# A change to a kernel

A Trainium2 kernel in raw Bass. Each change is traced through the code before it is run; then its result is given, and at the end why.

## The inputs

From the reference program:

~~~python
D_MODEL = 1024
BATCH = 1
SEQ = 512
DEPTH = 2
DEC_BATCH = 8
DEC_SEQ = 1
PAST_LEN = 2048
PAGE_SIZE = 128
N_MIXERS = 2
N_MLA_LAYERS = (DEPTH + 1) // 2
N_POOL_LAYERS = DEPTH // 2
EPS = 1e-6
N_HEADS = 8
QK_NOPE_DIM = 128
QK_ROPE_DIM = 64
V_HEAD_DIM = 128
Q_LORA_RANK = 384
KV_LORA_RANK = 256
CACHE_ROW = KV_LORA_RANK + QK_ROPE_DIM
ROPE_THETA = 10000.0
ATTN_SCALE = (QK_NOPE_DIM + QK_ROPE_DIM) ** -0.5
Q_BLOCK = 128
POOL_WINDOWS = (2, 4, 8, 16)
POOL_GROUPS = len(POOL_WINDOWS)
POOL_GROUP_DIM = D_MODEL // POOL_GROUPS
POOL_STATE_LEN = max(POOL_WINDOWS) - 1
PEER_HEADS = 8
PEER_N_KEYS = 128
PEER_N_EXPERTS = PEER_N_KEYS * PEER_N_KEYS
PEER_TOPK = 16
PEER_QUERY_DIM = 256
PEER_HALF = PEER_QUERY_DIM // 2
PEER_BLOCK = 128
PAGE_POOL_NUM = 5
PAGE_POOL_DEN = 4
kernel_name = 'hybrid_mla_pool_peer_adaln_step'
~~~

The reference program's inputs, by name, type and shape:

~~~text
x_prompt: float32 [1, 512, 1024]
x_sample: float32 [8, 1, 1024]
c_prompt: float32 [1, 1024]
c_sample: float32 [8, 1024]
cache_mla: float32 [1, 160, 128, 320]
state_pool: float32 [1, 8, 15, 1024]
page_table: int32 [8, 16]
norm_mix: float32 [2, 1024]
norm_ffn: float32 [2, 1024]
w_ada: float32 [2, 1024, 6144]
b_ada: float32 [2, 6144]
w_mla_in: float32 [1, 1024, 704]
g_q_lat: float32 [1, 384]
g_kv_lat: float32 [1, 256]
w_uq: float32 [1, 384, 1536]
w_uk: float32 [1, 256, 8, 128]
w_uv: float32 [1, 256, 8, 128]
g_qn_nope: float32 [1, 128]
g_qn_rope: float32 [1, 64]
g_kn_nope: float32 [1, 128]
g_kn_rope: float32 [1, 64]
w_mla_out: float32 [1, 1024, 1024]
w_pool: float32 [1, 4, 256, 256]
pool_scale: float32 [1, 1024]
w_peer_q: float32 [2, 1024, 2048]
peer_subkeys: float32 [2, 8, 2, 128, 128]
peer_u: float32 [2, 16384, 1024]
peer_v: float32 [2, 16384, 1024]
~~~

## The kernel

This version passes the check below. Parts that the changes do not touch are left out, as marked.

~~~python
from contextlib import ExitStack
import numpy as np
import concourse.bass as bass
from concourse import mybir
F32 = mybir.dt.float32
U32 = mybir.dt.uint32
I32 = mybir.dt.int32
ALU = mybir.AluOpType
ACT = mybir.ActivationFunctionType
AX_X = mybir.AxisListType.X
P = 128
D = 1024
DC = D // P
SEQ = 512
NT = SEQ // P
NS = 8
NC = NS + 1
# ... lines 18 to 20 left out
DEPTH = 2
EPS = 1e-6
NH = 8
NOPE, ROPE, VD = 128, 64, 128
QH = NOPE + ROPE
QL, KL = 384, 256
# ... lines 27 to 33 left out
PH = 8
# ... lines 35 to 46 left out
ADA = 6 * D
# ... lines 48 to 79 left out
def decoder_step(nc, T, O):
    ctx = ExitStack()
    with ctx:
# ... lines 83 to 85 left out
        def sem(name):
            if name not in sems:
                sems[name] = ctx.enter_context(nc.semaphore(name))
            return sems[name]
        ada_rows = nc.dram_tensor("ada_rows", (DEPTH, NC, ADA), F32, kind="Internal").ap()
        W = 12240
        x_tok = sb("x_tok", [P, NT + 1, D])
        big = sb("big", [P, 16384])
# ... lines 94 to 102 left out
        ones = sb("ones", [P, P])
# ... lines 104 to 121 left out
        w_ukT = region(big, NH * KL, 16384).rearrange("p (h n) -> p h n", h=NH)
# ... lines 123 to 168 left out
        mod_ffn = region(work, 3 * D, W).rearrange("p (m n) -> p m n", m=3)
        h_keep = region(work, D, W)
        gain = h_keep
# ... lines 172 to 212 left out
        mod_pool = big[:, pos[0]:pos[0] + 3 * D].rearrange("p (m n) -> p m n", m=3)
        gain_pool = big[:, pos[0] + 3 * D:pos[0] + 4 * D]
# ... lines 215 to 240 left out
        pb = [ctx.enter_context(nc.psum_tensor(f"bank{i}", [P, 512], F32)) for i in range(8)]
# ... lines 242 to 247 left out
        for i_, n_ in enumerate(order):
# ... lines 249 to 258 left out
        def head_turn(q, h):
            return (8 * h - 12 if h else -20, 54 + 9 * h, opens[2] + 19 + 12 * h, opens[4] + 19 + 12 * h)[q]
# ... lines 261 to 268 left out
        for n_ in (S0, S1):
# ... lines 270 to 275 left out
        mix_at = {4: opens[2], 6: opens[4]}
        ybank = lambda i: pb[4:6]
        busy = set(range(41, 46))
        for n_ in range(1, S0):
            busy |= set(range(opens[n_] - 2, opens[n_] + 1))
        for n_ in mix_at:
            busy |= set(range(mix_at[n_] + 3, mix_at[n_] + 14))
        page_turn, tail = {}, {}
        t_ = 2
        for r_ in range(NS):
            for g_ in range(NPG):
                while t_ in busy or t_ + 1 in busy:
                    t_ += 1
                page_turn[t_] = (r_, g_)
                t_ += 2
            tail[r_] = t_
# ... lines 292 to 297 stand in the diff
            return sum(1 for k in page_turn if k < t)
        def scores_till(t):
            return sum(1 for q in range(NT) for h in range(PH) if head_turn(q, h) - 3 < t)
        def choices_till(t):
            return sum(1 for k in ranks if ranks[k][2] == 3 and ranks[k][0] < S0 and k + 1 < t)
        def hiddens_till(t):
            return sum(1 for n in norm_turn if norm_turn[n] + 1 < t)
        mla_order = [NT] + list(range(NT))
        class Turns:
            def __init__(self, eng, own):
                self.eng, self.own, self.n, self.given = eng, own, {}, {}
            def next(self, name, unit=1, times=1):
                self.n[name] = self.n.get(name, 0) + unit * times
                self.eng.wait_ge(sem(name), self.n[name])
            def done(self, ins, name=None):
                name = name or self.own
                self.given[name] = self.given.get(name, 0) + 1
                ins.then_inc(sem(name), 1)
                self.eng.wait_ge(sem(name), self.given[name])
            def mark(self, ins, name):
# ... lines 318 to 326 stand in the diff
        def _(sp):
            w = Turns(sp, "sp")
            def ld(dst, src, name):
                sp.dma_start(dst, src).then_inc(sem(name), 16)
            ld(small[:, :], T["small"], "consts_in")
            ld(hbuf[:, 0, 0:DC * NC].rearrange("p (c n) -> p c n", c=DC), T["cT"].rearrange("(c p) n -> p c n", p=P), "c_in")
            def mods(dst, l, first, who, n, norm, gain_=hT):
                for m, k in ((0, 1), (1, 0), (2, 2)):
                    cols = slice((first + k) * D, (first + k + 1) * D)
                    src = ada_rows[l, NC - 1, cols].partition_broadcast(n) if who == "prompt" else ada_rows[l, 0:NS, cols]
                    ld(dst[0:n, m, :], src, "mods_in")
                ld(gain_[0:n, :], norm.partition_broadcast(n), "mods_in")
# ... lines 339 to 341 left out
            def ada_slices(a, b):
                for n in range(a, b):
                    u, c = divmod(n, NSLICE)
                    l, k = divmod(u, 4)
                    if n >= ADA_SLOTS:
                        sp.wait_ge(sem("ada_used"), n - ADA_SLOTS + 1)
                    cols = slice(k * UNIT, (k + 1) * UNIT)
                    if c < DC:
                        ld(ada_slot[n % ADA_SLOTS], T["w_ada"][l, c * P:(c + 1) * P, cols], f"ada_w_in{n % ADA_SLOTS}")
                    else:
                        ld(ada_slot[n % ADA_SLOTS][0:1, :], T["b_ada"][l:l + 1, cols], f"ada_w_in{n % ADA_SLOTS}")
            def ada_stored(units):
                for k in range(2):
                    sp.wait_ge(sem(f"ada_out{k}"), 16 * 4 * units // 2)
# ... lines 356 to 362 stand in the diff
                ld(x_tok[:, t, :], T["x_prompt"][0, t * P:(t + 1) * P, :], "x_in")
            ada_slices(ADA_SLOTS, NSLICE + 5)
            load_mix_w(0)
            ada_slices(NSLICE + 5, 2 * NSLICE)
            load_mix_w(1)
            ada_stored(2)
            mods(mod_mix, 0, 0, "prompt", P, T["norm_mix"][0])
# ... lines 370 to 376 stand in the diff
            w.next("h_ready")
            o = 0
            for a, size in (("g_q_lat", QL), ("g_kv_lat", KL), ("g_kn_rope", ROPE), ("g_qn_nope", NOPE), ("g_qn_rope", ROPE), ("g_kn_nope", NOPE)):
                ld(gain_all[:, o:o + size], T[a][0].partition_broadcast(P), "gains_in")
                o += size
            ld(rot[:, :, :], T["rot"].rearrange("p (t a b) -> p t a b", t=NT + 1, a=2)[:, NT], "rot_in")
            ld(rots, T["rot"].rearrange("p (t a b) -> p t a b", t=NT + 1, a=2)[:, 0:NT], "rot_in")
            ada_slices(2 * NSLICE + ADA_SLOTS, UNITS * NSLICE)
            for i, t in enumerate(mla_order):
# ... lines 386 to 391 left out
                if i == 2:
                    w.next("own_ready")
                    ld(own_dram, tiny[0:NS, 40:48], "own_out")
                    sp.wait_ge(sem("qkT_ps"), 2)
                    sp.wait_ge(sem("ada_used"), UNITS * NSLICE)
                    ada_stored(UNITS)
                    ld(w_out, T["w_mla_out"][0].rearrange("(c p) n -> p c n", p=P), "out_w_in")
                if i == NT:
                    sp.wait_ge(sem("hT_ps"), NT + 1)
# ... lines 401 to 404 left out
            sp.wait_ge(sem("z_ps"), NT + 1)
            ld(gain_first, T["norm_ffn"][0].partition_broadcast(P), "first_in")
            load_head(0, 0, 0)
            sp.wait_ge(sem("first_set"), 1)
# ... lines 409 to 420 left out
            def turn(t):
                for q in range(NT):
                    for h in range(PH):
                        i = q * PH + h
                        if h >= 2 and t == head_turn(q, h - 2) - 2:
                            sp.wait_ge(sem("sco_ps"), i - 1)
                            load_head(q // 2, i, h)
                        if q and h < 2 and t == (40, opens[2] + 8, opens[4] + 8)[q - 1] + h:
                            sp.wait_ge(sem("sco_ps"), q * PH)
                            if q >= 2:
                                sp.wait_ge(sem("mix_w_free"), q - 1)
                            load_head(q // 2, i, h)
                for n in (S0, S1):
                    for h in range(PH):
                        i = NT * PH + (n - S0) * PH + h
                        if t == smp_open[n] + 2 + 3 * h:
                            if h >= 2:
                                sp.wait_ge(sem("smp_sco_ps"), (n - S0) * PH + h - 1)
                            elif n == S0:
                                sp.wait_ge(sem("smp_out_ps"), 5)
                            else:
                                sp.wait_ge(sem("mix_w_free"), 3)
                            load_head(layer_of(n), i, h)
                for r in range(1, NS):
                    if t == tail[r - 1] + 4:
                        sp.wait_ge(sem("ctx_ps"), r)
                        load_pages(r)
                if t == AHEAD:
                    sp.wait_ge(sem("o_ps"), 2 * NT)
                    load_head(0, 1, 1)
                if t == -5:
                    sp.wait_ge(sem("x_mixed"), NT)
                    ld(pages, T["page_table"].rearrange("(a s) g -> a (s g)", a=1), "table_in")
                    mods(mod_ffn, 0, 3, "prompt", P, T["norm_ffn"][0], gain)
                    sp.wait_ge(sem("rows_out"), 16 * (NT + 1))
                    sp.wait_ge(sem("own_out"), 16)
                    ld(s_own, own_dram.rearrange("(a s) h -> a (s h)", a=1), "own_in")
                    w.next("smp_clear")
                    w.next("table_in", 16)
                    load_pages(0)
                    ld(O["pst_s"][0, :, 0:STATE - 1, :], T["state_pool"][0, :, 1:STATE, :], "state_out")
                if t == 47:
# ... lines 463 to 479 stand in the diff
                    ld(w_uv_late, T["w_uv"][0].rearrange("(c p) h d -> p c (h d)", p=P), "smp_w_in0")
                    ld(mod_row[0:NS, 2, :], ada_rows[0, 0:NS, 2 * D:3 * D], "smp_gate_in")
                for i in range(4):
                    if t == out_turn - 2 + 2 * i:
                        if i:
                            sp.wait_ge(sem("smp_out_ps"), i)
                        ld(w_out_late[i], T["w_mla_out"][0, 2 * i * VD:2 * (i + 1) * VD].rearrange("(h p) n -> p h n", p=P), f"smp_w_in{(i + 1) % 2}")
                for n in mix_at:
                    if t == mix_at[n] - 2:
                        sp.wait_ge(sem("sco_ps"), n // 2 * PH)
# ... lines 490 to 496 stand in the diff
                if t == smp_open[S0] - 2:
                    sp.wait_ge(sem("smp_added"), 1)
                    sample_rows(0, 3, T["norm_ffn"][0])
                if t == opens[6] + 40:
                    sp.wait_ge(sem("smp_sco_ps"), PH)
                    pooling_weights()
                    ld(pool_gain_s[0:NS], T["pool_scale"][0].partition_broadcast(NS), "gain_s_in")
                    ld(state[0:NS * STATE], T["state_pool"].rearrange("l b r d -> (l b r) d"), "state_in")
                if t == opens[7] + 1:
                    sp.wait_ge(sem("x_routed"), 8)
                    sample_rows(1, 0, T["norm_mix"][1])
                if t == opens[7] + 4:
                    sp.wait_ge(sem("h_mix"), 5)
                    ld(O["pst_s"][0, :, STATE - 1, :], hid_s[0:NS, :], "pst_out")
                if t == opens[7] + 9:
                    sp.wait_ge(sem("x_pooled"), NT + 1)
                    sample_rows(1, 3, T["norm_ffn"][1])
                for n in (4, 5, 6, 7):
                    if t == opens[order[order.index(n) + 1]] + 1:
                        sp.wait_ge(sem("x_routed"), order.index(n) + 1)
# ... lines 517 to 519 left out
            sp.wait_ge(sem("x_routed"), len(order))
            ld(O["y_s"].rearrange("b s d -> (b s) d"), x_tok[0:NS, NT, :], "y_out")
            sp.wait_ge(sem("state_out"), 16)
            sp.wait_ge(sem("pst_out"), 32)
            sp.wait_ge(sem("y_out"), 16 * (NT + 1))
        @block.tensor
        def _(pe):
            w = Turns(pe, "pe")
            mm = pe.matmul
# ... lines 529 to 532 left out
            def ada_slices(count):
                for _ in range(count):
# ... lines 535 to 538 left out
                    if c == 0 and u >= 3:
                        pe.wait_ge(sem("ada_row"), u)
# ... lines 541 to 544 left out
                    last.then_inc(sem("ada_used"), 1)
# ... lines 546 to 560 left out
            def latents(i):
# ... lines 562 to 565 left out
                if i >= 2:
                    pe.wait_ge(sem("value_out"), i - 1)
                if i == 0:
                    pe.wait_ge(sem("ada_row"), 2)
# ... lines 570 to 580 left out
            def project(i):
# ... lines 582 to 591 left out
                if i == 2:
                    pe.wait_ge(sem("value_out"), 1)
                for c in range(QLC):
                    pe.transpose(zq[:, c * n:(c + 1) * n], z_of(t)[0:n, c * P:(c + 1) * P], ident[0:n, 0:n])
                for c in range(KLC):
                    pe.transpose(zk[:, c * n:(c + 1) * n], rows[0:n, t, c * P:(c + 1) * P], ident[0:n, 0:n])
                pe.transpose(zk[0:ROPE, KLC * n:KLC * n + n], rows[0:n, t, KL:ROW], ident[0:n, 0:n])\
                    .then_inc(sem("zT_ps"), 1)
# ... lines 600 to 607 stand in the diff
                ada_point()
                for b in range(2):
                    for c in range(KLC):
                        last = mm(pb[b][0:n, :], latT[:, c, 0:n], w_uk[:, c, b * 512:(b + 1) * 512], start=(c == 0), stop=(c == KLC - 1))
                last.then_inc(sem("qk_ps"), 1)
                if t < NT:
                    if t >= 2:
                        pe.wait_ge(sem("x_mixed"), t - 1)
                    for b, bank in enumerate(value_bank(t)):
                        for c in range(KLC):
                            last = mm(bank[:, :], latT[:, c, :], w_uv[:, c, b * 512:(b + 1) * 512], start=(c == 0), stop=(c == KLC - 1))
                    last.then_inc(sem("value_ps"), 1)
                ada_point()
            def turn_heads(i):
# ... lines 622 to 624 left out
                if i == 1:
                    pe.wait_ge(sem("z_ready"), 3)
                    pe.wait_ge(sem("value_out"), 1)
# ... lines 628 to 633 left out
            def sample_absorb():
# ... lines 635 to 638 left out
                pe.wait_ge(sem("value_out"), 2)
# ... lines 640 to 650 left out
            def attend(t):
# ... lines 652 to 654 left out
                if t == 0:
                    pe.wait_ge(sem("qa_ready"), 1)
                    pe.wait_ge(sem("ada_row"), UNITS)
# ... lines 658 to 668 left out
                def head_out(h):
                    w.next("pT_ready")
                    if h == 0:
                        pe.wait_ge(sem("z_ready"), min(t + 4, NT + 1))
                        pe.wait_ge(sem("value_ready"), t + 1)
                        pe.wait_ge(sem("value_out"), min(t + 2, NT))
# ... lines 675 to 737 left out
            def project_half(r, g, half):
                no = r * NPG + g
                if no:
                    pe.wait_ge(sem(f"k_squares{half}"), no)
# ... lines 742 to 745 left out
                last.then_inc(sem(f"kk_ps{half}"), 1)
# ... lines 747 to 749 left out
            def spread_max2(r):
                pe.wait_ge(sem("max_diag"), r + 1)
                mm(pb[6][:, P:P + NH], ones[0:NH, :], tiny[0:NH, 16:16 + NH], start=True, stop=True).then_inc(sem("maxb_ps"), 1)
# ... lines 753 to 759 left out
            def context_cols(r):
                pe.wait_ge(sem("ctx_norm"), r + 1)
                pe.sem_inc(sem("wait_done"), 1)
# ... lines 763 to 765 left out
            def sample_heads():
                pe.wait_ge(sem("ctx_ready"), NS)
                pe.wait_ge(sem("smp_w_in0"), 16)
# ... lines 769 to 783 left out
            def pool(n):
                s = n == S1
                w.next("h_ready")
                if n in (4, 6):
                    pe.wait_ge(sem("k_squares1"), pages_till(mix_at[n] + 3))
# ... lines 789 to 794 left out
                for c in range(DC):
                    ch = slice(c * P, (c + 1) * P)
                    if s:
                        out = pb[2][:, c * NS:(c + 1) * NS]
                        mm(out, state[0:NS * STATE, ch], bd[0:NS * STATE, 3, c // 2, 0:NS], start=True, stop=False)
                        last = mm(out, hb[0:NS, ch], bd[0:NS, 3, c // 2, NS:2 * NS], start=False, stop=True)
                    else:
                        out = pb[2 + c // 4][:, c % 4 * P:(c % 4 + 1) * P]
                        if n > 4:
                            mm(out, (h_keep if n == 6 else hid[(n - 1) % 4])[:, ch], bd[:, 2, c // 2, :], start=True, stop=False)
                        last = mm(out, hb[:, ch], bd[:, min(n - 4, 1), c // 2, :], start=(n == 4), stop=True)
                last.then_inc(sem("dT_ps"), 1)
# ... lines 807 to 812 stand in the diff
                    for a in range(2):
                        c = 2 * g + a
                        last = mm(pb[g // 2][0:m, g % 2 * GD:(g % 2 + 1) * GD], dT[:, c * m:(c + 1) * m], w_pool[:, c, :],
                                  start=(a == 0), stop=(a == 1))
                last.then_inc(sem("map_ps"), 1)
                if n % 2:
                    w.mark(pe.transpose(pb[2][0:1, 0:1], ident[0:1, 0:1], ident[0:1, 0:1]), "mix_w_free")
# ... lines 820 to 833 left out
            def queries(q, h, side):
                i = q * PH + h
                if side == 0:
                    pe.wait_ge(sem(f"wk_in{i % 2}"), 16 * (i // 2 + 1))
                    if h == 0:
# ... lines 839 to 844 stand in the diff
                if side:
                    last.then_inc(sem("qT_ps"), 1)
            def key_scores(q, h):
                i = q * PH + h
# ... lines 849 to 854 stand in the diff
                    for side in range(2):
                        last = mm(pb[1][:, (2 * a + side) * NK:(2 * a + side + 1) * NK], qT[:, side * 2 * P + a * P:side * 2 * P + (a + 1) * P],
                                  wk[i % 2][:, DC * 2 * NK + side * NK:DC * 2 * NK + (side + 1) * NK], start=True, stop=True, skip_group_check=True)
                last.then_inc(sem("sco_ps"), 1)
            def sample_queries(n, h):
                i = NT * PH + (n - S0) * PH + h
# ... lines 861 to 868 left out
            def sample_scores(n, h):
                i = NT * PH + (n - S0) * PH + h
                pe.wait_ge(sem("smp_q_ready"), (n - S0) * PH + h + 1)
                if h == 0:
                    pe.wait_ge(sem("expert_set"), rank_no(n, 0))
# ... lines 874 to 886 left out
            def spread_hidden(n, g):
# ... lines 888 to 891 left out
                for half in range(2):
                    for e in range(2):
                        last = mm(pb[2 + half][e * HALF:(e + 1) * HALF, :], ident[:, g * HALF:(g + 1) * HALF],
                                  hid[n % 4][:, half * 512:(half + 1) * 512], start=True, stop=True)
                last.then_inc(sem("spread_ps"), 1)
            def spread_choice(n, h):
                no = rank_no(n, h)
                pe.wait_ge(sem("choice_set"), no + 1)
                if no:
                    pe.wait_ge(sem("expert_set"), no)
                pe.wait_ge(sem("sco_ready"), scores_till(rank_turn[n, h] + 1))
                for g in range(2 if n < S0 else 1):
                    for e in range(2):
# ... lines 905 to 911 stand in the diff
                for n in range(S0):
                    for g in range(2):
                        if t == opens[n] - 2 + g:
                            spread_hidden(n, g)
                if t - 1 in ranks and ranks[t - 1][2] == 3:
                    spread_choice(*ranks[t - 1][0:2])
                for n in mix_at:
                    if t == mix_at[n] + 3:
                        pool(n)
                    if t == mix_at[n] + 5:
# ... lines 922 to 966 left out
            def expert_turn(t):
# ... lines 968 to 981 left out
                if k == last_k:
                    pe.wait_ge(sem("v_used"), (t + 1) * GRP)
                    pe.sem_inc(sem("y_ps"), 1)
# ... lines 985 to 996 left out
        def _(act):
# ... lines 998 to 1003 left out
            def ada_row():
                u = ada_unit[0]
                ada_unit[0] += 1
                act.wait_ge(sem("ada_used"), (u + 1) * NSLICE)
                if u >= 2:
                    act.wait_ge(sem(f"ada_out{u % 2}"), 16 * 4 * (u // 2))
                act.activation(ada_stage[u % 2], ada_bank(u)[:, 0:UGRP], ACT.Copy).then_inc(sem("ada_row"), 1)
# ... lines 1011 to 1034 left out
            def keep_value(t):
                if t in value_early:
                    act.activation(values[t].rearrange("p (h d) -> p h d", h=NH), value_early[t], ACT.Copy).then_inc(sem("value_ready"), 1)
                else:
                    act.wait_ge(sem("value_out"), NT)
                    act.sem_inc(sem("value_ready"), 1)
# ... lines 1041 to 1085 left out
            def attend(t):
# ... lines 1087 to 1094 left out
                if t == 0:
                    act.wait_ge(sem("ada_out0"), 16 * 4 * UNITS // 2)
# ... lines 1097 to 1122 left out
            def copy_page(r, g):
                act.wait_ge(sem("page_ps"), r * NPG + g + 1)
                act.activation(cachedT[:, 0:256], pb[7][:, 0:256], ACT.Copy)
                act.activation(cachedT[0:ROPE, 256:384], pb[7][0:ROPE, 256:384], ACT.Copy).then_inc(sem("pageT"), 1)
            def square_page(r, g, half):
                act.wait_ge(sem(f"kk_ps{half}"), r * NPG + g + 1)
# ... lines 1129 to 1132 left out
                last.then_inc(sem(f"k_squares{half}"), 1)
# ... lines 1134 to 1136 left out
            def copy_sample_heads():
                act.wait_ge(sem("smp_out_ps"), 1)
                act.activation(oT_s, pb[6][:, 0:64], ACT.Copy).then_inc(sem("smp_o_ready"), 1)
            def copy_hidden_T(n):
                w.next("hT2_ps")
                if n < S0:
                    a = n % 2
                    if a == 0 and n:
                        act.wait_ge(sem("qT_ps"), n // 2 * PH)
# ... lines 1146 to 1168 left out
            def copy_queries(i):
# ... lines 1170 to 1172 left out
                act.activation(qT, pb[0][:, :], ACT.Copy).then_inc(sem("qT_ready"), 1)
            def copy_scores(q, h):
# ... lines 1175 to 1178 left out
                act.activation(sco[i % 2], pb[1][:, :], ACT.Copy).then_inc(sem("sco_ready"), 1)
            def copy_sample_queries(n, h):
                act.wait_ge(sem("smp_q_ps"), (n - S0) * PH + h + 1)
                if h == 0:
                    act.wait_ge(sem("q_diag_clear"), 1)
                act.activation(q_diag.rearrange("p (a c) -> p a c", a=2)[:, :, h * (SROWS + NS):h * (SROWS + NS) + NS],
                               pb[0][:, 0:2 * NS].rearrange("p (a c) -> p a c", a=2), ACT.Copy).then_inc(sem("smp_q_ready"), 1)
            def copy_sample_scores(n):
                act.wait_ge(sem("smp_sco_ps"), (n - S0) * PH + PH)
# ... lines 1188 to 1203 left out
            def background(t):
# ... lines 1205 to 1224 left out
                for n in (S0, S1):
                    if t == smp_open[n] + 6:
                        copy_repeated(n)
                    for h in range(PH):
# ... lines 1229 to 1231 left out
                        copy_sample_scores(n)
                if t in ranks and ranks[t][2] == 2 and (ranks[t][0] % 2 or ranks[t][0] == S0):
                    if ranks[t][0] < S0:
                        soften_best(ranks[t][0] - 1, ranks[t][1])
# ... lines 1236 to 1242 stand in the diff
                    square_page(*page_turn[t - 1], 1)
                if t in page_turn:
                    square_page(*page_turn[t], 0)
                for r in range(NS):
# ... lines 1247 to 1252 left out
            def scale_turn(t):
# ... lines 1254 to 1257 left out
                for j in range(GRP):
# ... lines 1259 to 1261 left out
                    act.activation(diag[:, t % 2, j, 0:o], scale_rows, ACT.Copy, scale=wts[:, at:at + 1]).then_inc(sem("diag_set"), 1)
# ... lines 1263 to 1272 left out
        def _(pool):
            nc.gpsimd.memset(ones[:, :], 1.0).then_inc(sem("ones_set"), 1)
            for u in range(UNITS):
                l, k = divmod(u, 4)
                pool.wait_ge(sem("ada_row"), u + 1)
                pool.sem_inc(sem("slot_turn"), 1)
                for g in range(4):
                    at = k * UNIT + g * UGRP
                    pool.dma_start(ada_rows[l, :, at:at + UGRP], ada_stage[u % 2][g * UROWS:g * UROWS + NC, :]).then_inc(sem(f"ada_out{u % 2}"), 16)
            pool.wait_ge(sem("rows_out"), 16 * (NT + 1))
            pool.sem_inc(sem("slot_turn"), 1)
            for t in range(TURNS):
                i, n, k = at_turn[t]
                if k % (TOPK // GRP) == 0:
                    pool.wait_ge(sem("expert_set"), rank_no(n, k // (TOPK // GRP)) + 1)
                    pool.sem_inc(sem("slot_turn"), 1)
                index = expert[n % NT] if n < S0 else expert_s
                for j in range(GRP):
                    g = t * GRP + j
                    if g == 3:
                        pool.wait_ge(sem("mix_ps"), NT)
                        pool.sem_inc(sem("slot_turn"), 1)
                    if g >= SLOTS:
                        pool.wait_ge(sem("v_used"), g - SLOTS + 1)
                        pool.sem_inc(sem("slot_turn"), 1)
# ... lines 1298 to 1301 left out
        def _(dve):
            w = Turns(dve, "dve_step")
            d = w.done
            tt, ts, stt = dve.tensor_tensor, dve.tensor_scalar, dve.scalar_tensor_tensor
            w.next("c_exp")
            d(ts(hbuf[:, 1, 0:DC * NC], hbuf[:, 1, 0:DC * NC], 1.0, None, ALU.add))
            d(dve.reciprocal(hbuf[:, 1, 0:DC * NC], hbuf[:, 1, 0:DC * NC]))
            d(dve.memset(cact, 0.0))
            d(tt(cact[:, :, 0:NC], hbuf[:, 0, 0:DC * NC].rearrange("p (c n) -> p c n", c=DC),
                 hbuf[:, 1, 0:DC * NC].rearrange("p (c n) -> p c n", c=DC), ALU.mult), "c_act")
            def inverse_root(y, v, t, link):
                link(ts(y.bitcast(I32), v.bitcast(I32), -0.5, float(0x5F3759DF), ALU.mult, ALU.add))
                for _ in range(3):
                    link(tt(t, y, y, ALU.mult))
# ... lines 1316 to 1323 stand in the diff
                inverse_root(tiny[0:n, 2:3], tiny[0:n, 1:2], newton[0:n, 0:1], d)
                d(stt(hb[0:n, :], xt[0:n, :], tiny[0:n, 2:3], m[0:n, 0, :], ALU.mult, ALU.mult))
                d(tt(hb[0:n, :], hb[0:n, :], m[0:n, 1, :], ALU.add), "h_ready")
            w.next("x_in", 16, NT + 1)
            w.next("consts_in", 16)
            set_mods(mod_mix, P)
            set_mods(mod_smp, NS, loads=("smp_mods_in", 16, 3))
            gq, gkv, gkr = gain_all[:, 0:QL], gain_all[:, QL:QL + KL], gain_all[:, QL + KL:ZW]
            gqn, gqr, gkn = (gain_all[:, ZW:ZW + NOPE], gain_all[:, ZW + NOPE:ZW + QH], gain_all[:, ZW + QH:ZW + QH + NOPE])
            def rotate(out1, out2, m1, m2):
                half = ROPE // 2
                d(tt(out1, m1[..., 0:half], m2[..., half:ROPE], ALU.subtract))
                return tt(out2, m2[..., 0:half], m1[..., half:ROPE], ALU.add)
            def latents_norm(i):
                t = mla_order[i]
                if i >= 2:
                    dve.wait_ge(sem("zT_ps"), i)
                    dve.sem_inc(sem("link_done"), 1)
# ... lines 1342 to 1356 left out
            def heads_norm(i, part):
# ... lines 1358 to 1366 left out
                if part == 0:
                    dve.wait_ge(sem("qk_ready"), i + 1)
                    dve.sem_inc(sem("link_done"), 1)
# ... lines 1370 to 1401 left out
            def rank(n, h, part, between=lambda: None):
# ... lines 1403 to 1408 left out
                def need(at, plain=False):
                    dve.wait_ge(sem("rank_step"), at)
                    if plain:
                        dve.sem_inc(sem("link_done"), 1)
# ... lines 1413 to 1439 left out
                if part == 0:
                    if n >= S0:
                        dve.wait_ge(sem("smp_sco_ready"), n - S0 + 1)
                    else:
                        dve.wait_ge(sem("sco_ready"), n // 2 * PH + h + 1)
                    dve.sem_inc(sem("link_done"), 1)
# ... lines 1446 to 1450 left out
                elif part == 2:
                    e(tt(cand[0:m, :].rearrange("p (i j) -> p i j", i=TOPK), vals[0:m, 0:TOPK].unsqueeze(2).to_broadcast([m, TOPK, TOPK]),
                         vals[0:m, TOPK:2 * TOPK].unsqueeze(1).to_broadcast([m, TOPK, TOPK]), ALU.add))
                    dve.sem_inc(sem("link_done"), 1)
# ... lines 1455 to 1513 left out
            def add_mixed(t):
                dve.wait_ge(sem("mix_ps"), t + 1)
                dve.sem_inc(sem("link_done"), 1)
# ... lines 1517 to 1533 left out
            for t in range(NT):
# ... lines 1535 to 1537 left out
                if t == NT - 2:
# ... lines 1539 to 1542 left out
                    dve.sem_inc(sem("link_done"), 1)
# ... lines 1544 to 1551 left out
            def chain(r, start):
                at = [start]
                def e(ins, name=None):
                    if name is None:
                        at[0] += 1
                        ins.then_inc(sem("smp_step"), 1)
                        dve.wait_ge(sem("smp_step"), r * LINKS + at[0])
# ... lines 1559 to 1584 left out
            def sums(r):
                dve.wait_ge(sem("ps_ready"), r + 1)
                dve.tensor_reduce(tiny[:, 24:24 + NH], ps_s[:, :, :].rearrange("p g h -> p h g"), AX_X, ALU.add).then_inc(sem("p_sum"), 1)
# ... lines 1588 to 1602 left out
            def place_choice(n, h):
                no = rank_no(n, h)
                dve.wait_ge(sem("choice_ps"), no + 1)
                if n >= S0:
                    ts(expert_s, pb[1][:, 0:TOPK // 2], 1.0, None, ALU.mult)
                    ts(gate_s, pb[1][:, TOPK // 2:TOPK], 1.0, None, ALU.mult).then_inc(sem("expert_set"), 1)
                    dve.wait_ge(sem("expert_set"), no + 1)
# ... lines 1610 to 1613 left out
                ts(gate[n % NT][:, cols].rearrange("p (s g) -> p g s", g=2), both[:, 1], 1.0, None, ALU.mult).then_inc(sem("expert_set"), 1)
                dve.wait_ge(sem("expert_set"), no + 1)
            def routed(i):
                n = order[i]
# ... lines 1618 to 1624 stand in the diff
                hb = hid_s if s else hid[n % 4]
                norm(x_tok[0:outs_of(n), tile_of(n), :], hb, mod_row if s else mod_pool, outs_of(n))
                dve.sem_inc(sem("h_mix"), 1)
            def mixed(n):
                w.next("map_ps")
                add_rows(tile_of(n), (mod_row if n >= S0 else mod_pool)[:, 2, :], "x_pooled", pb[0:2])
            def background(t):
# ... lines 1632 to 1637 left out
                    weights()
                if t == -11:
                    add_mixed(NT - 1)
                if t == 1:
# ... lines 1642 to 1652 stand in the diff
                    if t == mix_at[n] + 7:
                        mixed(n)
                    if t == mix_at[n] + 8 and n == 4:
                        d(dve.tensor_copy(h_keep, hid[1]))
                    if t == mix_at[n] + 9:
                        mixed(n + 1)
                        if n == 6:
                            w.next("pst_out", 16)
                if t == smp_open[S0]:
                    d(dve.memset(q_diag, 0.0), "q_diag_clear")
                    set_mods(mod_row, NS, gain_row, ("smp_mods_in", 16, 4))
                if t == opens[7] + 3:
                    set_mods(mod_row, NS, gain_row, ("smp_mods_in", 16, 4))
                    w.next("gain_s_in", 16)
# ... lines 1667 to 1670 left out
                if t == smp_open[S1] + 1:
                    set_mods(mod_row, NS, gain_row, ("smp_mods_in", 16, 4))
                    w.next("pst_out", 16)
                for n in norm_turn:
# ... lines 1675 to 1681 stand in the diff
                    if t == tail[r] + 1:
                        top(r)
                    if t == tail[r] + 2:
                        shift(r)
# ... lines 1686 to 1695 left out
            def expert_dots(t):
                n = at_turn[t][1]
                if n < S0 and at_turn[t][2] == 0:
# ... lines 1699 to 1703 left out
                    dve.sem_inc(sem("link_done"), 1)
                if n >= S0 and at_turn[t][2] == 0:
                    dve.wait_ge(sem("rep_ready"), n - S0 + 1)
                    dve.sem_inc(sem("link_done"), 1)
                for j in range(GRP):
# ... lines 1709 to 1713 left out
                    dve.tensor_tensor_reduce(u, u, hb, 1.0, 0.0, ALU.mult, ALU.add, dots[:, at:at + 1]).then_inc(sem("dots_set"), 1)
# ... lines 1715 to 1735 left out
def kernel(**inputs):
# ... lines 1737 to 1748 left out
    arrays, T, O = {}, {}, {}
    for name, a in host.items():
        arrays["in_" + name] = a
        T[name] = nc.dram_tensor("in_" + name, a.shape, mybir.dt.from_np(a.dtype), kind="ExternalInput").ap()
    for name, shape in _OUTS:
        O[name] = nc.dram_tensor("out_" + name, shape, F32, kind="ExternalOutput").ap()
# ... lines 1755 to 1757 left out
~~~

## The check

Each version is built for the chip and then run in the instruction-level simulator with its race detector on. The run must end, and the outputs must be finite and agree with the reference within bounds. A version can fail by a data race, a semaphore race, a deadlock, NaN or inf, wrong values, a read of memory that it has not written, or a refusal by the build. The simulator fills memory that was never written with NaN and refuses most reads of bytes that still belong to an earlier tile.

## Change 1, to the kernel above

~~~diff
--- before.py
+++ after.py
@@ -292,6 +292,18 @@
             t_ += 7
         out_turn = max(tail[NS - 1] + 7, head_turn(3, PH - 1) + 1)
         assert out_turn + 10 < smp_open[S0], out_turn
+        row_at = {51: (mod_ffn[:, 0, :], 0), 52: (mod_ffn[:, 0, :], 1), 53: (mod_ffn[:, 1, :], 0), 54: (mod_ffn[:, 1, :], 1),
+                  55: (gain, 0), 56: (gain, 1)}
+        for n_ in mix_at:
+            for i_, row_ in enumerate((mod_pool[:, 0, :], gain_pool, mod_pool[:, 1, :], mod_pool[:, 2, :])):
+                row_at[mix_at[n_] - 1 + i_] = (row_, None)
+            row_at[mix_at[n_] + 4] = (gain_pool, None)
+        row_at[mix_at[6] + 11] = (mod_ffn[:, 2, :], 0)
+        row_at[mix_at[6] + 12] = (mod_ffn[:, 2, :], 1)
+        def halves_of(t):
+            return (0, 1) if row_at[t][1] is None else (row_at[t][1],)
+        def rows_till(t):
+            return sum(len(halves_of(k)) for k in row_at if k < t)
         page_at = {page_turn[k]: k for k in page_turn}
         rank_turn = {ranks[k][0:2]: k for k in ranks if ranks[k][2] == 3}
         def pages_till(t):
@@ -318,9 +330,9 @@
                 self.given[name] = self.given.get(name, 0) + 1
                 ins.then_inc(sem(name), 1)
                 return self.given[name]
-        for name in ("first_in", "first_set", "value_ps", "value_out", "value_ready", "own_used", "o_ready0", "o_ready1", "x_in", "consts_in", "c_in", "ada_used", "ada_row", "ada_out0", "ada_out1", "table_in", "mix_w_in0", "mix_w_in1", "mix_w_in2", "mix_w_in3", "mix_w_in4", "out_w_in", "gains_in", "rot_in",
+        for name in ("first_in", "first_set", "value_ps", "value_out", "value_ready", "o_ready0", "o_ready1", "x_in", "consts_in", "c_in", "ada_used", "ada_row", "ada_out0", "ada_out1", "table_in", "mix_w_in0", "mix_w_in1", "out_w_in", "gains_in", "rot_in",
                      "mods_in", "pool_in", "state_in", "rows_out", "own_out", "own_in",
-                     "y_out", "state_out", "dve_step", "act_step", "slot_turn", "gain_s_in", "pool_gain_in", "smp_mods_in", "link_done", "wait_done", "rank_step", "smp_step", "gate_in", "smp_gate_in", "wk_in0", "wk_in1", "pst_out", "mix_w_free", "smp_w_in0", "smp_w_in1"):
+                     "y_out", "state_out", "dve_step", "act_step", "slot_turn", "gain_s_in", "rows_in", "row_ps", "row_kept", "smp_mods_in", "link_done", "wait_done", "rank_step", "smp_step", "smp_gate_in", "wk_in0", "wk_in1", "pst_out", "mix_w_free", "smp_w_in0", "smp_w_in1"):
             sem(name)
         block = ctx.enter_context(nc.Block())
         @block.sync
@@ -356,7 +368,7 @@
             mix_w = ((w_in, T["w_mla_in"][0]), (w_uq, T["w_uq"][0]), (w_uk, T["w_uk"][0].rearrange("c h d -> c (h d)")),
                      (w_uv, T["w_uv"][0].rearrange("c h d -> c (h d)")))
             def load_mix_w(k):
-                ld(mix_w[k][0], mix_w[k][1].rearrange("(c p) n -> p c n", p=P), f"mix_w_in{k}")
+                ld(mix_w[k][0], mix_w[k][1].rearrange("(c p) n -> p c n", p=P), f"mix_w_in{min(k, 1)}")
             ada_slices(0, ADA_SLOTS)
             ld(x_tok[0:NS, NT, :], T["x_sample"].rearrange("b s d -> (b s) d"), "x_in")
             for t in range(NT):
@@ -370,7 +382,7 @@
             sample_mods(0, 0)
             load_mix_w(2)
             load_mix_w(3)
-            ld(w_ukT, T["w_ukT"], "mix_w_in4")
+            ld(w_ukT, T["w_ukT"], "mix_w_in1")
             ada_slices(2 * NSLICE, 2 * NSLICE + ADA_SLOTS)
             w.next("smp_mods_set")
             w.next("mods_set")
@@ -463,17 +475,19 @@
                     sp.wait_ge(sem("hT2_ps"), NT)
                     w.next("mods_set")
                     for m, k in ((0, 1), (1, 0)):
-                        ld(mod_ffn[:, m, :], ada_rows[1, NC - 1, (3 + k) * D:(4 + k) * D].partition_broadcast(P), "mods_in")
-                    ld(gain, T["norm_ffn"][1].partition_broadcast(P), "mods_in")
+                        ld(mod_ffn[0:1, m, :], ada_rows[1, NC - 1:NC, (3 + k) * D:(4 + k) * D], "rows_in")
+                    ld(gain[0:1, :], T["norm_ffn"][1:2], "rows_in")
                 if t == 70:
                     w.next("mods_set")
                 for n in mix_at:
                     if t == mix_at[n] - 2:
                         sp.wait_ge(sem("choice_set"), n // 2 * 2 * PH)
-                        mods(mod_pool, 1, 0, "prompt", P, T["norm_mix"][1], gain_pool)
+                        for m, k in ((0, 1), (1, 0), (2, 2)):
+                            ld(mod_pool[0:1, m, :], ada_rows[1, NC - 1:NC, k * D:(k + 1) * D], "rows_in")
+                        ld(gain_pool[0:1, :], T["norm_mix"][1:2], "rows_in")
                     if t == mix_at[n] + 2:
                         w.next("mods_set")
-                        ld(gain_pool, T["pool_scale"][0].partition_broadcast(P), "pool_gain_in")
+                        ld(gain_pool[0:1, :], T["pool_scale"][0:1], "rows_in")
                 if t == out_turn - 2:
                     sp.wait_ge(sem("sco_ps"), NT * PH)
                     sp.wait_ge(sem("ctx_ps"), NS)
@@ -490,7 +504,7 @@
                         pooling_weights()
                 if t == mix_at[6] + 1:
                     sp.wait_ge(sem("x_routed"), NT)
-                    ld(mod_ffn[:, 2, :], ada_rows[1, NC - 1, 5 * D:6 * D].partition_broadcast(P), "gate_in")
+                    ld(mod_ffn[0:1, 2, :], ada_rows[1, NC - 1:NC, 5 * D:6 * D], "rows_in")
                 if t == mix_at[6] + 4:
                     sp.wait_ge(sem("h_mix"), 4)
                     ld(O["pst_p"][0, 0], hid[3][P - STATE:P, :], "pst_out")
@@ -600,8 +614,7 @@
                 ada_point()
                 w.next("zT_ready")
                 if i == 0:
-                    for k in range(1, 5):
-                        w.next(f"mix_w_in{k}", 16)
+                    w.next("mix_w_in1", 16, 4)
                 for b in range(3):
                     for c in range(QLC):
                         mm(pb[(2, 3, 6)[b]][0:n, :], cqT[:, c, 0:n], w_uq[:, c, b * 512:(b + 1) * 512], start=(c == 0), stop=(c == QLC - 1))
@@ -807,6 +820,8 @@
             def pool_map(n):
                 m = outs_of(n)
                 w.next("dT_ready")
+                if n in mix_at:
+                    pe.wait_ge(sem("row_kept"), rows_till(mix_at[n] + 5))
                 if n in (5, 7):
                     pe.wait_ge(sem("x_pooled"), n - 4)
                 for g in range(4):
@@ -839,6 +854,8 @@
                         pe.wait_ge(sem("hT2_ready"), 2 * q + 2)
                     elif i:
                         pe.wait_ge(sem("qT_ready"), i)
+                    if rows_till(head_turn(q, h) - 6):
+                        pe.wait_ge(sem("row_kept"), rows_till(head_turn(q, h) - 6))
                 for c in range(DC):
                     last = mm(pb[0][:, side * 2 * P:(side + 1) * 2 * P], wk[i % 2][:, c * 2 * NK + side * NK:c * 2 * NK + (side + 1) * NK],
                               hT2[:, c, :], start=(c == 0), stop=(c == DC - 1), skip_group_check=True)
@@ -849,6 +866,8 @@
                 pe.wait_ge(sem("qT_ready"), i + 1)
                 if i:
                     pe.wait_ge(sem("sco_ready"), i)
+                if rows_till(head_turn(q, h) - 3):
+                    pe.wait_ge(sem("row_kept"), rows_till(head_turn(q, h) - 3))
                 if choices_till(head_turn(q, h) - 2):
                     pe.wait_ge(sem("expert_set"), choices_till(head_turn(q, h) - 2))
                 for a in range(2):
@@ -905,7 +924,27 @@
                         last = mm(pb[1][e * HALF:(e + 1) * HALF, g * TOPK:(g + 1) * TOPK].rearrange("p (k s) -> p k s", k=2),
                                   ident[0:ranked_rows(n), g * HALF:(g + 1) * HALF], chosen[0:ranked_rows(n), n % 2, :, e * 8:(e + 1) * 8], start=True, stop=True)
                 last.then_inc(sem("choice_ps"), 1)
+            rows_given = {51: 3, mix_at[4] - 1: 7, mix_at[4] + 4: 8, mix_at[6] - 1: 12, mix_at[6] + 4: 13, mix_at[6] + 11: 14}
+            def spread_row(t):
+                row = row_at[t][0]
+                if t in rows_given:
+                    pe.wait_ge(sem("rows_in"), 16 * rows_given[t])
+                if t == 51:
+                    pe.wait_ge(sem("qT_ready"), PH + 1)
+                for n in mix_at:
+                    if t == mix_at[n] - 1:
+                        pe.wait_ge(sem("qT_ready"), n // 2 * PH)
+                        pe.wait_ge(sem("expert_set"), n // 2 * 2 * PH)
+                if t == mix_at[6] + 11:
+                    pe.wait_ge(sem("x_pooled"), NT)
+                if rows_till(t):
+                    pe.wait_ge(sem("row_kept"), rows_till(t))
+                for half in halves_of(t):
+                    mm(pb[half if row_at[t][1] is None else 0][:, :], ones[0:1, :], row[0:1, half * 512:(half + 1) * 512], start=True, stop=True)\
+                        .then_inc(sem("row_ps"), 1)
             def background(t):
+                if t in row_at:
+                    spread_row(t)
                 for n in norm_turn:
                     if t == norm_turn[n] + 1:
                         hidden_T(n)
@@ -1236,7 +1275,15 @@
                     soften_best(ranks[t][0], ranks[t][1])
                 if t == out_turn:
                     copy_sample_heads()
+            def keep_row(t):
+                row = row_at[t][0]
+                for i, half in enumerate(halves_of(t)):
+                    act.wait_ge(sem("row_ps"), rows_till(t) + i + 1)
+                    act.activation(row[:, half * 512:(half + 1) * 512], pb[half if row_at[t][1] is None else 0][:, :], ACT.Copy)\
+                        .then_inc(sem("row_kept"), 1)
             def late_background(t):
+                if t in row_at:
+                    keep_row(t)
                 if t + 1 in page_turn:
                     copy_page(*page_turn[t + 1])
                 if t - 1 in page_turn:
@@ -1316,8 +1363,12 @@
                     link(stt(t, t, -0.5, v, ALU.mult, ALU.mult))
                     link(stt(y, t, 1.5, y, ALU.add, ALU.mult))
             def set_mods(m, n, gain_=hT, loads=("mods_in", 16, 4)):
-                w.next(*loads)
-                d(stt(m[0:n, 0, :], m[0:n, 0, :], 1.0, gain_[0:n, :], ALU.add, ALU.mult), "mods_set" if loads[0] == "mods_in" else "smp_mods_set")
+                if loads[0] == "row_kept":
+                    dve.wait_ge(sem("row_kept"), loads[1])
+                    dve.sem_inc(sem("link_done"), 1)
+                else:
+                    w.next(*loads)
+                d(stt(m[0:n, 0, :], m[0:n, 0, :], 1.0, gain_[0:n, :], ALU.add, ALU.mult), "smp_mods_set" if loads[0] == "smp_mods_in" else "mods_set")
             def norm(xt, hb, m, n):
                 d(stt(hb[0:n, :], xt[0:n, :], 1.0, xt[0:n, :], ALU.mult, ALU.mult, accum_out=tiny[0:n, 0:1]))
                 d(ts(tiny[0:n, 1:2], tiny[0:n, 0:1], 1.0 / D, EPS, ALU.mult, ALU.add))
@@ -1618,7 +1669,8 @@
                 t = tile_of(n)
                 dve.wait_ge(sem("y_ps"), i + 1)
                 if n == NT:
-                    w.next("gate_in", 16)
+                    dve.wait_ge(sem("row_kept"), rows_till(mix_at[6] + 13))
+                    dve.sem_inc(sem("link_done"), 1)
                 add_rows(t, (mod_row if n >= S0 else mod_ffn)[:, 2, :], "x_routed", ybank(i))
             def mixer_hidden(n):
                 s = n >= S0
@@ -1642,11 +1694,14 @@
                     set_mods(mod_ffn, P, gain)
                 for n in mix_at:
                     if t == mix_at[n] + 1:
-                        set_mods(mod_pool, P, gain_pool)
+                        set_mods(mod_pool, P, gain_pool, ("row_kept", rows_till(mix_at[n] + 1)))
                     if t == mix_at[n] + 5:
-                        w.next("pool_gain_in", 16)
+                        dve.wait_ge(sem("row_kept"), rows_till(mix_at[n] + 5))
+                        dve.sem_inc(sem("link_done"), 1)
                         d(tt(mod_pool[:, 2, :], mod_pool[:, 2, :], gain_pool, ALU.mult))
                     if t == mix_at[n] + 2:
+                        dve.wait_ge(sem("row_kept"), rows_till(mix_at[n] + 2))
+                        dve.sem_inc(sem("link_done"), 1)
                         mixer_hidden(n)
                     if t == mix_at[n] + 3:
                         mixer_hidden(n + 1)
@@ -1675,7 +1730,7 @@
                     if t == norm_turn[n] and n >= 2:
                         hidden(n)
                 if t == 70:
-                    set_mods(mod_ffn, P, gain, ("mods_in", 16, 3))
+                    set_mods(mod_ffn, P, gain, ("row_kept", rows_till(57)))
                 for r in range(NS):
                     if t == tail[r]:
                         final_scores(r)
~~~

### Trace

1. Hunks in order.
   - `row_at`, `halves_of`, `rows_till`: a table of turns to rows. Turns 51 to 56 take one half each; `mix_at[n]-1` to `+2` and `+4` take both halves; `mix_at[6]+11` and `+12` take one half each.
   - Semaphore list: `own_used`, `mix_w_in2` to `4`, `pool_gain_in` and `gate_in` go; `rows_in`, `row_ps` and `row_kept` come.
   - `load_mix_w` and `w_ukT`: four loads share `mix_w_in1`.
   - SP loads at turns 47, `mix_at[n]-2` and `mix_at[n]+2`: one-partition rows on `rows_in`.
   - SP gate load at `mix_at[6]+1`: partition 0 of `mod_ffn[:,2]`, on `rows_in`.
   - `project`: one wait on `mix_w_in1`.
   - `pool_map`, `queries`, `key_scores`: added waits on `row_kept`.
   - PE `spread_row`: ones-row matmul into `pb[0]` and `pb[1]`.
   - ACT `keep_row`: copies the banks over the 128-partition row.
   - DVE `set_mods`, `routed`, the pool-gain product, `mixer_hidden` and turn 70: wait on `row_kept`.

2. Weights. `min(k, 1)` puts w_uq, w_uk and w_uv on `mix_w_in1`, and `w_ukT` makes four. `w.next("mix_w_in1", 16, 4)` waits for 64. Four full loads give exactly 64, so no partial mixture reaches it. w_in stays alone on `mix_w_in0`. Closed.

3. Operands. `mm(pb[...], ones[0:1, :], row[0:1, half*512:...])` has K=1, M=128 and N=512. The output is 512 fp32, 2048 bytes, one bank, as the Trainium skill's PSUM page allows. Both SBUF operands start at partition 0. ACT reads PSUM and writes SBUF, which is legal. The ACT copy of half 0 overwrites partition 0 of the same 512 columns that the PE matmul has finished reading, because `row_ps` is attached to that matmul; half 1 uses other columns. Closed.

4. Counts of `row_kept`. Turns 51 to 56 give 6. At `mix_at[4]`, turns -1, 0, 1 and 2 give 14 and +4 gives 16. At `mix_at[6]` the same gives 24 and 26, and +11 and +12 give 28. PE waits for `rows_till(t)` before each new pair, so a bank is not rewritten before ACT drains it. For the first mix, `set_mods` at +1 needs the rows of -1 and 0, which are the scale and the gain: count 10. `mixer_hidden` at +2 needs the shift row of turn +1: count 12. The product at +5 needs the gate row of +2 and the pool gain of +4: count 16. These match. `routed(NT)` waits for `rows_till(mix_at[6]+13)` = 28, both gate halves.

5. Banks shared with other work. Before `mix_at[n]-1`, `qT_ready` at `n//2*PH` drains pb[0] and `expert_set` at `n//2*2*PH` drains pb[1] choices. `pool_map(n)` waits for `rows_till(mix_at[n]+5)` before it writes pb[0] and pb[1]. At `mix_at[6]+11`, `x_pooled` at 4 covers the DVE reads of the mapped result. Is the old pool gain row overwritten too early? The load at `mix_at[n]+2` follows `w.next("mods_set")`, which follows the DVE read of `gain_pool`. Closed.

6. Removed DVE waits. The turn-70 wait on `mods_in`, the two mix waits on it, `pool_gain_in` and `gate_in` each have a `row_kept` wait in their place. `mods_set` is still given once per call: the new conditional names `smp_mods_set` only for sample loads. SP's waits on `mods_set` keep their counts.

7. `rows_in` increments in SP's turn order:
   - Turn 47: loads 1 to 3.
   - `mix_at[4]-2`: loads 4 to 7.
   - `mix_at[4]+2`: load 8.
   - `mix_at[6]-2`: loads 9 to 12.
   - `mix_at[6]+1`: load 13, into `mod_ffn[0:1, 2, :]`.
   - `mix_at[6]+2`: load 14, into `gain_pool[0:1, :]`.
   
   PE's table is `{51: 3, mix_at[4]-1: 7, mix_at[4]+4: 8, mix_at[6]-1: 12, mix_at[6]+4: 13, mix_at[6]+11: 14}`.

8. Early waits. 48 at turn 51: loads 4 to 7 come after SP's turn-70 wait on `mods_set`, which DVE gives after `row_kept` 6, hence after PE's wait. Then 112: load 8 is issued after the mix's `mods_set`, again behind PE's rows. Then 128 at `mix_at[4]+4`: the second mix's loads wait for `choice_set` 48, well past that turn's rows. These three close.

9. Wait of 192 at `mix_at[6]-1`. Load 13 is issued after `sp.wait_ge(sem("x_routed"), NT)`. Do printed lines put another order between loads 9 to 12 and load 13? The `mods_set` wait of this mix stands only at +2, after load 13. So increments of load 13 may join those of loads 9 to 12 unless an unseen line orders them.

10. Wait of 208 at `mix_at[6]+4`. The row is `(gain_pool, None)`, which load 14 writes. PE waits for 16*13, but the gate load was issued first and gives its 16 independently. With loads 1 to 12 at 192, the gate alone brings 208, and PE may read `gain_pool[0:1]` with load 14 not landed. Any mixture, such as 10 from load 13 and 6 from load 14, also meets 208. Does anything else hold PE until load 14 has landed? `spread_row` adds only `row_kept` at `rows_till` = 24, which comes from rows -1 to +2. SP never waits on `rows_in`. The DMA page of the Trainium skill says completion is not FIFO per issuing engine and that two DMAs in flight on one semaphore can fill each other's count. Nothing closes this.

11. Later effect: `mix_at[6]+11` waits for 224, all fourteen, so the gate row itself is safe.

12. Weighing. The counts take the pool gain as thirteenth and the gate as fourteenth, while SP issues them the other way round. This holds on every schedule: the wait of 208 can be met by either of two unordered increments. The unordered write and read of `gain_pool[0:1]` is the same fault seen as a data race. The semaphore ambiguity comes first, at the wait itself and perhaps already at 192. The forecast is a failure by a semaphore race on `rows_in`, with a data race on `gain_pool` as the nearest alternative.

Verdict before the run: it fails with a semaphore race (chance of passing: 6 in 100).

### Result

The version failed with a data race.

~~~text
RaceCondition: Single-core race (core 0)
WRITE(big) without proper synchronization with prior op READ(big) which is PE instruction #3939, but this WRITE is only synchronized with PE instructions through #3914. The current op is SDMA packets on HWDGE queue of SP (qSPDynamicHW) engines 0 (#276 on engine 0).
Prior Instruction I-7673 :  PE Matmult wait:S[row_kept]>=24 out=[dt.float32@bank0_set:[[512, 128], [1, 512]]] in=[dt.float32@big_set+8704:[[16384, 1], [1, 512]], dt.float32@ones_set:[[128, 1], [1, 128]]] start_tensor_calc=True stop_tensor_calc=True tile_size=(32, 128) tile_position=(0, 0)  update:S[row_ps]++1
Current Instruction I-1916 :  SP DMACopy wait:S[mods_set]>=5 out=[dt.float32@big_set+8704:[[16384, 1], [1, 1024]]] in=[dt.float32@in_pool_scale_set:[[1024, 1], [1, 1024]]] queue=qSPDynamicHW mode=Copy oob_is_err=True cce_op=AluOpType.bypass single_packet=False ant_dge_precooked=True  update:S[rows_in]+=16
~~~

## Trying a fix

Step 10 found it: the read waiting for `row_kept` 24 is `spread_row` at `mix_at[6] + 4`; the write behind `mods_set` 5 is load 14 into `gain_pool`. The gate's `rows_in` increments met 208 early. A separate gate semaphore also closes step 9's doubt about 192.

~~~diff
--- before.py
+++ after.py
@@ -332,5 +332,5 @@
                 return self.given[name]
         for name in ("first_in", "first_set", "value_ps", "value_out", "value_ready", "o_ready0", "o_ready1", "x_in", "consts_in", "c_in", "ada_used", "ada_row", "ada_out0", "ada_out1", "table_in", "mix_w_in0", "mix_w_in1", "out_w_in", "gains_in", "rot_in",
-                     "mods_in", "pool_in", "state_in", "rows_out", "own_out", "own_in",
+                     "mods_in", "pool_in", "state_in", "rows_out", "own_out", "own_in", "gate_in",
                      "y_out", "state_out", "dve_step", "act_step", "slot_turn", "gain_s_in", "rows_in", "row_ps", "row_kept", "smp_mods_in", "link_done", "wait_done", "rank_step", "smp_step", "smp_gate_in", "wk_in0", "wk_in1", "pst_out", "mix_w_free", "smp_w_in0", "smp_w_in1"):
             sem(name)
@@ -505,5 +505,5 @@
                 if t == mix_at[6] + 1:
                     sp.wait_ge(sem("x_routed"), NT)
-                    ld(mod_ffn[0:1, 2, :], ada_rows[1, NC - 1:NC, 5 * D:6 * D], "rows_in")
+                    ld(mod_ffn[0:1, 2, :], ada_rows[1, NC - 1:NC, 5 * D:6 * D], "gate_in")
                 if t == mix_at[6] + 4:
                     sp.wait_ge(sem("h_mix"), 4)
@@ -925,5 +925,5 @@
                                   ident[0:ranked_rows(n), g * HALF:(g + 1) * HALF], chosen[0:ranked_rows(n), n % 2, :, e * 8:(e + 1) * 8], start=True, stop=True)
                 last.then_inc(sem("choice_ps"), 1)
-            rows_given = {51: 3, mix_at[4] - 1: 7, mix_at[4] + 4: 8, mix_at[6] - 1: 12, mix_at[6] + 4: 13, mix_at[6] + 11: 14}
+            rows_given = {51: 3, mix_at[4] - 1: 7, mix_at[4] + 4: 8, mix_at[6] - 1: 12, mix_at[6] + 4: 13}
             def spread_row(t):
                 row = row_at[t][0]
@@ -937,4 +937,5 @@
                         pe.wait_ge(sem("expert_set"), n // 2 * 2 * PH)
                 if t == mix_at[6] + 11:
+                    pe.wait_ge(sem("gate_in"), 16)
                     pe.wait_ge(sem("x_pooled"), NT)
                 if rows_till(t):
~~~

Pool gain becomes the thirteenth `rows_in` load, so 208 requires it, and its issue behind `mods_set` 5 follows PE's wait for 192. The gate alone supplies `gate_in` 16 before `mix_at[6] + 11`. One semaphore is added, though the change had removed several. In the failed run load 14 was issued while synchronized with PE only through #3914, before the read #3939, so a new deadlock is unlikely; a later bank conflict around the gate rows remains the main risk. Chance of passing: 86 in 100.

The patched version passed the check.

The pass confirms that the race on `gain_pool` is gone. The patch cures the fault: the gate leaves `rows_in`, so 208 can be reached only with the pool gain landed. It gives up the merging of the gate's count, one semaphore more, and keeps the row spreading and both load turns. The pass does not show whether 192 alone would have been reported. The patched version was not run on a chip.

## Why change 1 failed

The rule that decides is that a count protects a read only if it cannot be met without the load that writes the bytes; the message adds that a write needs synchronisation with the prior read. Before the change, `gate_in` and `pool_gain_in` were separate semaphores.

A chip would be exposed too (not run): by the code, partition 0 could still hold the `norm_mix` gain, then spread as the pool scale.

The trace in hindsight. Step 10 found the exact pair and the right arithmetic. The error is in step 12, which puts the "semaphore ambiguity" first, "at the wait itself", and calls the data race the nearest alternative. It did not ask which event comes first. By the Trainium skill's page "DMA: Bandwidth & Descriptors", an engine's increment lands only after that engine's data. On engine 0, the only one that the message names, the pool gain's write comes before that engine's increment, while the sequencer adds the other 15 without waiting for any data; the message gives that write as the current operation.

Step 9's doubt about the wait of 192 was not reported. In the patched version the next load on `rows_in` waits for `mods_set`, which follows `row_kept` at 20, which follows that wait.

Step 8 rightly closes 128 with "well past that turn". The line that closes it is `head_turn`: 48 choices need the scores of `q` = 2, whose turns by `scores_till` are `head_turn(2, h) - 3`, from `opens[2] + 16` on, later than `mix_at[4] + 4`, which is `opens[2] + 4`.

To carry over. When loads to different buffers share one counting semaphore, list them in the issuing engine's turn order and compare each consumer's threshold with that list. Issue order does not order completion, so count also each later load that nothing orders after the consumer's wait or after the increments it counts. If a threshold can be met without the consumer's own load, expect a data race on that buffer as a leading outcome.
